# A change to a kernel

A Trainium2 kernel in raw Bass. Each change is traced through the code before it is run; then its result is given, and at the end why.

## The inputs

From the reference program:

~~~python
D_MODEL = 1024
BATCH = 1
SEQ = 512
DEPTH = 2
CONV_WIDTH = 3
HEAD_DIM = 64
N_HEADS = D_MODEL // HEAD_DIM
N_KV_GROUPS = 4
HEADS_PER_GROUP = N_HEADS // N_KV_GROUPS
N_BRANCH = 3
N_KV_SLOTS = 2 * N_BRANCH
CMP_BLOCK = 32
CMP_STRIDE = 16
CMP_HIDDEN = 256
SLC_BLOCK = 64
N_SELECT = 16
WINDOW = 512
Q_BLOCK = 128
FORCE_BONUS = 1000.0
ROPE_THETA = 10000.0
N_GROUPS = 4
EXPERTS_PER_GROUP = 8
N_EXPERTS = N_GROUPS * EXPERTS_PER_GROUP
TOP_K_INNER = 2
D_EXPERT = D_MODEL // 2
DISPATCH_ROWS = 256
RMS_EPS = 1e-6
kernel_name = 'hybrid_shortconv_nsa_hmoe'
_drawn_inputs = setup_inputs
def setup_inputs(seed: int = 0) -> dict:
    key = jax.random.key(seed)
    ks = iter(jax.random.split(key, 32))
    f32 = jnp.float32
    def nrm(shape, scale):
        return jax.random.normal(next(ks), shape, f32) * scale
    d = D_MODEL
    n_a = DEPTH // 2
    n_b = DEPTH - n_a
    gd = N_KV_GROUPS * HEAD_DIM
    qd = N_HEADS * HEAD_DIM
    cin = CMP_BLOCK * HEAD_DIM
    return {
        'x': nrm((BATCH, SEQ, d), 1.0),
        'positions': jnp.tile(jnp.arange(SEQ, dtype=jnp.int32)[None, :], (BATCH, 1)),
        'norm_mix': 1.0 + nrm((DEPTH, d), 0.02),
        'norm_ffn': 1.0 + nrm((DEPTH, d), 0.02),
        'conv_w_in': nrm((n_a, d, 3 * d), d ** -0.5),
        'conv_w': nrm((n_a, CONV_WIDTH, d), CONV_WIDTH ** -0.5),
        'conv_w_out': nrm((n_a, d, d), d ** -0.5),
        'norm_kv': 1.0 + nrm((d,), 0.02),
        'w_kv': nrm((d, N_KV_SLOTS * gd), d ** -0.5),
        'cmp_pos_k': nrm((CMP_BLOCK, HEAD_DIM), 0.1),
        'cmp_w1_k': nrm((cin, CMP_HIDDEN), cin ** -0.5),
        'cmp_w2_k': nrm((CMP_HIDDEN, HEAD_DIM), CMP_HIDDEN ** -0.5),
        'cmp_pos_v': nrm((CMP_BLOCK, HEAD_DIM), 0.1),
        'cmp_w1_v': nrm((cin, CMP_HIDDEN), cin ** -0.5),
        'cmp_w2_v': nrm((CMP_HIDDEN, HEAD_DIM), CMP_HIDDEN ** -0.5),
        'attn_w_in': nrm((n_b, d, qd + N_BRANCH * N_HEADS), d ** -0.5),
        'attn_w_out': nrm((n_b, qd, d), qd ** -0.5),
        'router_group_w': nrm((DEPTH, d, N_GROUPS), d ** -0.5),
        'router_group_b': nrm((DEPTH, N_GROUPS), 0.01),
        'router_expert_w': nrm((DEPTH, d, N_EXPERTS), d ** -0.5),
        'router_expert_b': nrm((DEPTH, N_EXPERTS), 0.01),
        'expert_w_gate': nrm((DEPTH, N_EXPERTS, d, D_EXPERT), d ** -0.5),
        'expert_w_up': nrm((DEPTH, N_EXPERTS, d, D_EXPERT), d ** -0.5),
        'expert_w_down': nrm((DEPTH, N_EXPERTS, D_EXPERT, d), D_EXPERT ** -0.5),
        'norm_final': 1.0 + nrm((d,), 0.02),
    }
def setup_inputs(seed=0):
    import zlib
    import numpy as np
    out = dict(_drawn_inputs(seed))
    spreads = {}
    factors = {'norm_kv': 6.137,
     'cmp_pos_k': 6.974,
     'router_group_b': 24.514,
     'norm_final': 8.478,
     'cmp_pos_v': 6.065}
    for name, (base, spread) in spreads.items():
        noise = np.random.default_rng([zlib.crc32(name.encode()), seed]).standard_normal(out[name].shape)
        drawn = base * np.exp(spread * noise) if base else spread * noise
        out[name] = __import__('jax').numpy.asarray(drawn.astype(out[name].dtype))
    for name, factor in factors.items():
        out[name] = (out[name] * factor).astype(out[name].dtype)
    return out
~~~

## The kernel

This version passes the check below. Parts that the changes do not touch are left out, as marked.

~~~python
import math
from contextlib import ExitStack
import concourse.bass as bass
from concourse import mybir
ALU = mybir.AluOpType
ACT = mybir.ActivationFunctionType
AX = mybir.AxisListType
F32 = mybir.dt.float32
F32R = mybir.dt.float32r
BF16 = mybir.dt.bfloat16
I32 = mybir.dt.int32
U32 = mybir.dt.uint32
P = 128
S = 512
D = 1024
NT = S // P
NK = D // P
EPS = 1e-6
NEG = -1e30
HD = 64
NH = 16
NG = 4
HPG = NH // NG
NBR = 3
CMP = 32
STRIDE = 16
NCMP = (S - CMP) // STRIDE + 1
NBLK = 32
HID = 256
NJ = CMP // 2
SCALE = HD ** -0.5
MAGIC = 12582912.0
# ... lines 33 to 35 left out
G = 4
EPG = 8
E = G * EPG
F = D // 2
KF = F // P
C = 64
N_OVF = 2 * S // C
# ... lines 43 to 46 left out
NR = 18
ORDER = ((0, 1, 2, 3, 4, 5, 6, 7, 12, 13, 14, 15, 8, 9, 10, 11, 16, 17),
# ... lines 49 to 52 left out
GS = PAIR * C
HK = NK // 2
NCH = E + N_OVF
NTK = 2 * NT
class Chain:
    def __init__(self, eng, sem, base=0):
        self.eng, self.sem, self.n, self.base = eng, sem, 0, base
    def step(self, ins):
        self.n += 1
        ins.then_inc(self.sem, 1)
        self.eng.wait_ge(self.sem, self.base + self.n)
class Mem:
    pass
def program(nc, a, out):
    with ExitStack() as ctx:
        m = Mem()
        m.a, m.out = a, out
        def sb(name, shape, dt=F32):
            return ctx.enter_context(nc.sbuf_tensor(name, shape, dt))
        def sem(name):
            return ctx.enter_context(nc.semaphore(name))
# ... lines 74 to 80 left out
        m.ident = sb("ident", [P, P])
        m.identb = sb("identb", [P, P], BF16)
        m.before = sb("before", [P, P], BF16)
        m.ones = sb("ones", [P, P], BF16)
        m.iota = sb("iota", [P, S])
# ... lines 86 to 89 left out
        m.part = sb("part", [P, 1])
# ... lines 91 to 93 left out
        m.banks = ctx.enter_context(nc.psum_tensor("ps", [P, 8, 512], F32))
        m.ps = [m.banks[:, i, :] for i in range(8)]
# ... lines 96 to 122 left out
def moe_memory(nc, m, L, ctx):
    m.load[L] = [m.sem(f"load{L}_{q}") for q in range(NR)]
    m.raw2 = ctx.enter_context(nc.sbuf_tensor(f"raw2_{L}", [P, NR0 - NPIECE, PIECE], F32))
    m.slot = ctx.enter_context(nc.sbuf_tensor(f"m{L}_slot", [P, NT, 2], F32))
def right(nc, ctx, *specs):
    return [ctx.enter_context(nc.sbuf_tensor(name, shape, dt, side="right")) for name, shape, dt in specs]
def overlay(nc, side, *specs):
    with ExitStack() as ctx:
        return [ctx.enter_context(nc.sbuf_tensor(name, shape, dt, side=side)) for name, shape, dt in specs]
# ... lines 132 to 137 left out
def setup(nc, m):
# ... lines 139 to 141 left out
    with nc.Block() as block:
# ... lines 143 to 147 left out
        def _(pool):
            pool.memset(m.ident[:], 0.0).then_inc(filled, 1)
            pool.memset(m.ones[:], 1.0).then_inc(filled, 1)
            pool.iota(m.iota[:], [[1, S]], base=0, channel_multiplier=0,
                      allow_small_or_imprecise_dtypes=True).then_inc(filled, 1)
            pool.iota(m.part[:], [[1, 1]], base=0, channel_multiplier=1,
                      allow_small_or_imprecise_dtypes=True).then_inc(filled, 1)
            pool.wait_ge(filled, 4)
            pool.affine_select(out=m.ident[:], in_=m.ident[:], compare_op=ALU.not_equal, fill=1.0, base=0,
                               pattern=[[-1, P]], channel_multiplier=1).then_inc(filled, 1)
            pool.affine_select(out=m.before[:], in_=m.ones[:], compare_op=ALU.is_gt, fill=0.0, base=0,
                               pattern=[[1, P]], channel_multiplier=-1).then_inc(filled, 1)
            pool.wait_ge(filled, 6)
            pool.tensor_copy(m.identb[:], m.ident[:]).then_inc(m.ready, 1)
            pool.wait_ge(m.ready, 1)
        @block.vector
        def _(dve):
            dve.wait_ge(filled, 4)
            for i in range(NTK):
                c = dve.tensor_scalar(m.token[:, i // 2, i % 2:i % 2 + 1], m.part[:], float(P * (i // 2) + 1), None, ALU.add)
            c.then_inc(m.coded, 1)
            dve.wait_ge(m.coded, 1)
class Norm:
    def __init__(self, m, name, n):
        self.m, self.n = m, n
        self.sq, self.ms, self.rt = m.sem(name + "_squares"), m.sem(name + "_mean"), m.sem(name + "_root")
        self.own, self.xn = m.sem(name + "_own"), m.sem(name + "_normed")
        self.tr = m.sem(name + "_transposed")
# ... lines 176 to 185 left out
    def vector_root(self, dve, t):
        m = self.m
        self.steps = self.steps or Chain(dve, self.own)
        own, ms, rs, tmp = self.steps, m.ss[:, 4 + t:5 + t], m.rstd[:, self.n, t:t + 1], m.ss[:, 8:9]
        dve.wait_ge(self.rt, t + 1)
        own.step(dve.reciprocal(rs, rs))
        own.step(dve.scalar_tensor_tensor(out=tmp, in0=rs, scalar=rs, in1=ms, op0=ALU.mult, op1=ALU.mult))
        own.step(dve.scalar_tensor_tensor(out=rs, in0=tmp, scalar=1.5, in1=rs, op0=ALU.add, op1=ALU.mult))
# ... lines 194 to 196 left out
    def tensor(self, pe, xn):
        for t in range(NT):
            pe.wait_ge(self.xn, t + 1)
            for k in range(NK):
                tr = pe.transpose(self.m.ps[k][:, t * P:(t + 1) * P], xn[:, t, k * P:(k + 1) * P], self.m.ident[:])
                if t == NT - 1:
                    tr.then_inc(self.tr, 1)
def conv_mixer(nc, m, r, hT, u, csb, y):
    a = m.a
    CW = 256
    NCH = D // CW
    with ExitStack() as ctx:
        def sb(name, shape, dt=F32):
            return ctx.enter_context(nc.sbuf_tensor(name, shape, dt))
# ... lines 211 to 220 left out
        s_ev = [m.sem("c_hT_act"), m.sem("c_hT_dve")]
# ... lines 222 to 241 left out
        def _(act):
            act.activation(m.rstd[:, 4, 0:1], m.part[:], ACT.Sqrt)
# ... lines 244 to 247 left out
            for k in range(0, NK, 2):
                act.wait_ge(nrm.tr, k + 1)
                act.activation(hT[:, k, :], m.ps[k][:], ACT.Copy, scale=gain[:, k:k + 1]).then_inc(s_ev[0], 1)
# ... lines 251 to 260 left out
        def _(dve):
# ... lines 262 to 271 left out
            for k in range(1, NK, 2):
                dve.wait_ge(nrm.tr, k + 1)
                dve.tensor_scalar(hT[:, k, :], m.ps[k][:], gain[:, k:k + 1], None, ALU.mult).then_inc(s_ev[1], 1)
# ... lines 275 to 290 left out
        def _(pe):
            nrm.tensor(pe, xn)
            for j in range(NK):
# ... lines 294 to 296 left out
                for i, c in enumerate((1, 2, 0)):
                    pe.wait_ge(s_win[n % 2][c], 16 * (n // 2 + 1))
                    for k in range(NK):
                        if j == 0 and i == 0:
                            pe.wait_ge(s_ev[k % 2], k // 2 + 1)
                        mm = pe.matmul(m.ps[3 * (j % 2) + i][:],
                                       win[:, n % 2, k, c, (j % 2) * P:(j % 2 + 1) * P], hT[:, k, :],
                                       start=(k == 0), stop=(k == NK - 1))
                    mm.then_inc(s_proj, 1)
            pe.wait_ge(s_wout, 16)
            pe.wait_ge(s_gated, NK)
            r.tensor(pe, gated, wout)
PIECES = (("expert_w_gate", 0), ("expert_w_up", 0), ("expert_w_gate", 1), ("expert_w_up", 1),
          ("expert_w_down", 0), ("expert_w_down", 1))
def ring(m, L, p):
    slot = ORDER[L][p % NR]
    if slot >= NR0:
        return m.raw3[:, slot - NR0, :]
    return m.raw[:, slot, :] if slot < NPIECE else m.raw2[:, slot - NPIECE, :]
def load_piece(sp, m, L, p, e):
    name, half = PIECES[p % NPIECE]
    rows = "e (h p k) n -> h e p (k n)" if name == "expert_w_down" else "e (p h k) n -> h e p (k n)"
    w = m.a[name][L].rearrange(rows, p=P, h=2)[half]
    w = w[e] if isinstance(e, int) else w[bass.ds(e, 1)].rearrange("e p n -> (e p) n")
    sp.dma_start(ring(m, L, p), w).then_inc(m.load[L][p % NR], 16)
def prefetch(sp, m, L, pieces):
    for p in pieces:
        load_piece(sp, m, L, p, p // NPIECE)
def by_k(x):
    return x.rearrange("p (q k) -> p k q", k=NK)
def by_k_out(x):
    return x.rearrange("p (k q) -> p k q", k=NK)
class Router:
    def __init__(self, nc, m, L, keep, tmp):
        self.nc, self.m, self.L = nc, m, L
        def sb(ctx, name, shape, dt=F32):
            side = "right" if ctx is keep else "left"
            return ctx.enter_context(nc.sbuf_tensor(f"r{L}_{name}", shape, dt, side=side))
        def sem(name):
            return m.sem(f"r{L}_{name}")
        self.wr, self.bias, self.lg = sb(tmp, "wr", [P, NK, NL]), sb(tmp, "bias", [P, NL]), sb(tmp, "lg", [P, NL])
        self.el, self.t32, self.falling = sb(tmp, "el", [P, E]), sb(tmp, "t32", [P, E]), sb(tmp, "falling", [P, E])
        self.oh, self.slot = sb(tmp, "oh", [P, 2, NT, E]), sb(tmp, "slot", [P, NT, E])
        self.late, self.gain = sb(tmp, "late", [P, NT, E]), sb(tmp, "gain", [P, NK])
        self.gp = sb(keep, "gp", [P, NK])
        self.inc = sb(keep, "inc", [P, E])
        self.gl, self.gexp = sb(keep, "gl", [P, NT, G]), sb(keep, "gexp", [P, NT, G])
        self.top = sb(keep, "top", [P, 2, NT])
        self.w = sb(keep, "w", [P, 4, NT])
        self.tabf = sb(keep, "tabf", [1, N_OVF + 1])
        self.rhot, self.chot, self.ctok, self.cwts = overlay(
            nc, "right", (f"r{L}_rhot", [P, NTK, C], F32R), (f"r{L}_chot", [P, NTK, NCH], F32),
            (f"r{L}_ctok", [P, NTK, NCH], F32R), (f"r{L}_cwts", [P, NTK, NCH], F32))
        self.coded = sb(keep, "coded", [P, NTK * (C + 3 * NCH)])
        self.idx, self.tok = sb(keep, "idx", [P, NCH // PAIR], U32), sb(keep, "tok", [P, NCH])
        self.rows = sb(keep, "rows", [P, 2, D])
        self.pos, self.col = sb(tmp, "pos", [P, 2, NTK]), sb(tmp, "col", [P, NCH])
        self.far = sb(tmp, "far", [P, NCH])
# ... lines 355 to 361 stand in the diff
        self.s_sq, self.s_ms, self.s_rt, self.s_xn = sem("squares"), sem("mean"), sem("root"), sem("normed")
        self.s_tr, self.s_ev = [sem("turned_low"), sem("turned_high")], [sem("hT_act"), sem("hT_dve")]
        self.s_wg = sem("weights_scaled")
        self.s_lg, self.s_one, self.s_rank, self.s_slots = sem("logits"), sem("onehot"), sem("ranks"), sem("slots_ready")
        self.s_ge, self.s_e = sem("exp_ready"), sem("exp_done")
        self.s_hot, self.s_tok, self.s_idx = sem("places_coded"), sem("tokens_found"), sem("indices")
        self.s_out, self.s_rows, self.s_zero = [sem("x_out_even"), sem("x_out_odd")], [sem("rows_even"), sem("rows_odd")], sem("rows_zeroed")
        self.s_cw, self.s_root = sem("weights_coded"), sem("rms_inverted")
        self.s_w, self.s_gb, self.s_own, self.s_own2 = sem("weights_in"), sem("gain_in"), sem("own"), sem("own_tail")
        self.s_table, self.s_places = sem("overflow_table"), sem("places_read")
        self.n = 1 + 2 * L
    def work(self, place):
        half = NK * S // 2
        self.xn = place[:, 0:half].rearrange("p (b d) -> p b d", b=2)
        self.hT = place[:, half:2 * half].rearrange("p (b k q) -> p b k q", b=2, k=NK)
    def sync_weights(self, sp):
        a, L = self.m.a, self.L
        with self.nc.allow_non_contiguous_dma(reason="router weights are 1% of the bytes"):
            sp.dma_start(self.wr[:, :, 0:G], a["router_group_w"][L].rearrange("(k p) g -> p k g", p=P)).then_inc(self.s_w, 16)
            sp.dma_start(self.wr[:, :, G:], a["router_expert_w"][L].rearrange("(k p) g -> p k g", p=P)).then_inc(self.s_w, 16)
            sp.dma_start(self.gp[:], a["norm_ffn"][L].rearrange("(p k) -> p k", k=NK)).then_inc(self.s_gb, 16)
            sp.dma_start(self.gain[:], a["norm_ffn"][L].rearrange("(k p) -> p k", p=P)).then_inc(self.s_w, 16)
            sp.dma_start(self.bias[:, 0:G], a["router_group_b"][L:L + 1, :].broadcast_to([P, G])).then_inc(self.s_w, 16)
            sp.dma_start(self.bias[:, G:], a["router_expert_b"][L:L + 1, :].broadcast_to([P, E])).then_inc(self.s_w, 16)
# ... lines 386 to 411 stand in the diff
                if t2 == t:
# ... lines 413 to 422 stand in the diff
                    if k == NK - 1:
                        mm.then_inc(self.s_o, 1)
                    if k == 1 and h == 0 and t:
                        turn(t - 1, 1)
                    if k == 1 and h == 1:
                        turn(t, 0)
                if h == 0 and t:
                    logits(t - 1, 1)
# ... lines 431 to 438 stand in the diff
                           start=(t == 0), stop=(t == NT - 1))
        mm.then_inc(self.s_rank, 1)
        pe.wait_ge(self.s_hot, 1)
        self.tensor_table(pe, m.ps[4], self.rhot[:], self.ctok[:], 1).then_inc(self.s_tok, 1)
    def tensor_table(self, pe, bank, rows, cols, halves):
        for i in range(NTK):
            for u in range(halves):
                mm = pe.matmul(bank[u * C:(u + 1) * C, 0:NCH], rows[:, i, :], cols[:, i, :],
                               start=(i == 0), stop=(i == NTK - 1))
        return mm
# ... lines 449 to 455 stand in the diff
            act.wait_ge(self.s_ms, t + 1)
            act.activation(m.rstd[:, self.n, t:t + 1], m.ss[:, 4 + t:5 + t], ACT.Sqrt, scale=-2.0).then_inc(self.s_rt, 1)
        def moved(t):
            act.wait_ge(self.s_tr[0], t + 1)
            if t >= 2:
                act.wait_ge(self.s_lg, t - 1)
            act.activation(self.hT[:, t % 2, 0:4, :].rearrange("p k q -> p (k q)"), m.ps[4][:], ACT.Copy
                           ).then_inc(self.s_ev[0], 1)
        def normed(t):
            act.wait_ge(self.s_root, t + 1)
            act.activation(by_k_out(self.xn[:, t % 2, :]), by_k(m.x[:, t, :]), ACT.Copy,
                           scale=m.rstd[:, self.n, t:t + 1]).then_inc(self.s_xn, 1)
        for t in range(NT):
            moved(t)
            squares(t)
            normed(t)
        act.wait_ge(self.s_ge, 1)
        act.activation(self.gexp[:], self.gl[:], ACT.Exp).then_inc(self.s_e, 1)
        act.activation(self.w[:, 1, :], self.w[:, 0, :], ACT.Exp).then_inc(self.s_e, 1)
    def first_rows(self, pool):
        pool.wait_ge(self.s_o, 1)
        pool.memset(self.rows[:], 0.0).then_inc(self.s_zero, 1)
        pool.wait_ge(self.s_zero, 1)
    def gather(self, pool, q):
        pool.indirect_dma_start(out=self.rows[:, q % 2, :], out_offset=None, in_=self.m.rows_x[self.L][:, :],
                                in_offset=bass.IndirectOffsetOnAxis(ap=self.idx[:, q:q + 1], axis=0),
                                bounds_check=S - 1, oob_is_err=False).then_inc(self.s_rows[q % 2], 16)
# ... lines 483 to 492 stand in the diff
            dve.tensor_scalar(ms, m.ss[:, t:t + 1], -0.5 / D, -0.5 * EPS, ALU.mult, ALU.add).then_inc(self.s_ms, 1)
            dve.wait_ge(self.s_rt, t + 1)
            own.step(dve.reciprocal(rs, rs))
# ... lines 496 to 506 stand in the diff
                                              op0=ALU.is_equal, op1=ALU.mult))
            own.step(dve.tensor_reduce(self.c1[:, 0:1], scratch, AX.X, ALU.max))
        def choose(t):
            dve.wait_ge(self.s_lg, t + 1)
            own.step(dve.scalar_tensor_tensor(out=self.lg[:], in0=m.ps[6][:, t * NL:(t + 1) * NL],
                                              scalar=m.rstd[:, self.n, t:t + 1], in1=self.bias[:],
                                              op0=ALU.mult, op1=ALU.add))
            gl, neg = self.lg[:, 0:G], self.t4[:, 1, :]
            first_max(gl, G, self.c1[:, 1:2], self.t4[:, 0, :])
            own.step(dve.tensor_scalar(neg, self.t4[:, 0, :], self.c1[:, 0:1], NEG, ALU.not_equal, ALU.mult))
# ... lines 517 to 523 stand in the diff
                if k == 0:
# ... lines 525 to 536 stand in the diff
                              ).then_inc(self.s_wg, 1)
            dve.wait_ge(self.s_wg, 1)
        def slots():
            rank = m.ps[7][:, 0:NT * E].rearrange("p (t e) -> p t e", t=NT)
            cnt = m.ps[7][:, NT * E:(NT + 1) * E]
            ovn, begin = self.ovn[:], self.begin[:]
            def each(x):
# ... lines 544 to 559 stand in the diff
            own.step(c)
            dve.tensor_reduce(m.slot[:].rearrange("p t k -> p k t"), self.oh[:], AX.X, ALU.add).then_inc(self.s_slots, 1)
            dve.wait_ge(self.s_slots, 1)
        def table():
            slot = m.slot[:].rearrange("p t k -> p (t k)")
            col, row = self.pos[:, 0], self.pos[:, 1]
            own.step(dve.tensor_scalar(col, slot, 0.5 - C / 2, MAGIC * C, ALU.add, ALU.add))
            own.step(dve.tensor_scalar(col, col, MAGIC * C, None, ALU.subtract))
            own.step(dve.tensor_tensor(row, slot, col, ALU.subtract))
            dve.tensor_tensor(self.chot[:], self.col[:].unsqueeze(1).broadcast_to([P, NTK, NCH]),
                              col.unsqueeze(2).broadcast_to([P, NTK, NCH]), ALU.is_equal).then_inc(self.s_own, 1)
            own.n += 1
            own.step(dve.tensor_tensor(self.rhot[:], m.iota[:, 0:C].unsqueeze(1).broadcast_to([P, NTK, C]),
                                       row.unsqueeze(2).broadcast_to([P, NTK, C]), ALU.is_equal))
            dve.tensor_tensor(self.ctok[:], self.chot[:], m.token[:].rearrange("p t k -> p (t k)").unsqueeze(2)
                              .broadcast_to([P, NTK, NCH]), ALU.mult).then_inc(self.s_hot, 1)
            found = m.ps[4][0:C, 0:NCH]
            far = self.far[0:C, :]
            dve.wait_ge(self.s_tok, 1)
            own.step(dve.tensor_scalar(far, found, 0.5, FAR, ALU.is_lt, ALU.mult))
            for u in range(PAIR):
                dve.scalar_tensor_tensor(out=self.idx[u * C:(u + 1) * C, :], in0=found[:, u::PAIR], scalar=-1.0,
                                         in1=far[:, u::PAIR], op0=ALU.add, op1=ALU.add).then_inc(self.s_idx, 1)
        constants()
        for t in range(NT):
            add(t, 0)
            if t:
# ... lines 587 to 595 stand in the diff
        choose(NT - 1)
        slots()
        table()
    def vector_tail(self, dve):
        m, w = self.m, self.w
        own = Chain(dve, self.s_own2)
        dve.wait_ge(self.s_e, 2)
        own.step(dve.tensor_reduce(w[:, 2, :], self.gexp[:], AX.X, ALU.add))
        own.step(dve.tensor_scalar(w[:, 3, :], w[:, 1, :], 1.0, None, ALU.add))
        own.step(dve.tensor_tensor(w[:, 2, :], w[:, 2, :], w[:, 3, :], ALU.mult))
        own.step(dve.reciprocal(m.wts[:, :, 0], w[:, 2, :]))
# ... lines 607 to 612 stand in the diff
        own.step(dve.tensor_reduce(self.tabf[:, 1:], self.tab, AX.X, ALU.add))
        own.step(dve.tensor_scalar(self.tabf[:], self.tabf[:], float(E - 1), None, ALU.min))
        own.step(dve.tensor_copy(m.ovf_e[:], self.tabf[:]))
        dve.tensor_copy(m.novf[:], self.inc[0:1, E - 1:E]).then_inc(self.s_table, 1)
        for u in range(2):
            own.step(dve.tensor_scalar(self.tok[u * C:(u + 1) * C, :], m.ps[4][0:C, 0:NCH], 1.0, None, ALU.subtract))
        dve.nop().then_inc(self.s_places, 1)
def may_wait(eng, s, v):
    if not isinstance(v, int) or v > 0:
        eng.wait_ge(s, v)
def experts(nc, m, L, r):
    with ExitStack() as ctx:
        def sb(name, shape, dt=F32):
            return ctx.enter_context(nc.sbuf_tensor(f"e{L}_{name}", shape, dt))
        def sem(name):
            return m.sem(f"e{L}_{name}")
        m.raw3 = sb("raw3", [P, NR - NR0, PIECE])
        rows = r.rows
        xT = sb("xT", [P, 2, NK, GS])
        r.tab = xT[0:1, 0, :, :].rearrange("p k s -> p (k s)")[:, 0:N_OVF * E].rearrange("p (j e) -> p j e", e=E)
        sg_hid = sb("sg_hid", [P, F])
        hid, sg = sg_hid[0:C, :], sg_hid[C:P, :]
        hT = sb("hT", [P, KF, C])
        yhi, ylo = sb("yhi", [P, NY, 512], F32R), sb("ylo", [P, NY, 512], F32R)
        pick = sb("pick", [P, PAIR, S], F32R)
        wtab = sb("wtab", [P, NCH])
        gb = r.coded[:, 0:D]
        s_xt, s_xev = sem("x_transposed"), sem("x_evicted")
        s_used = sem("weights_used")
        s_sg, s_hid = sem("silu"), sem("hidden")
        s_ht, s_hev = sem("h_transposed"), sem("h_evicted")
        s_wt, s_wtab = sem("weight_table"), sem("weight_table_copied")
        s_yhi, s_ylo, s_pick = sem("y_high"), sem("y_low"), sem("picked")
        s_comb, s_add = sem("combined"), sem("added")
        s_last, s_sum = sem("last_combined"), sem("last_added")
        s_gb, s_y, s_out = sem("gain_in"), sem("scaled"), sem("out")
        s_olo, s_end_hi, s_end_lo = sem("overflow_low"), sem("end_high"), sem("end_low")
        ps_gu, ps_h, ps_y, ps_t = m.ps[0], m.ps[3], m.ps[4], m.ps[6]
        ps_c = ((m.ps[1], m.ps[2]), (m.ps[5], m.ps[7]))
        load = m.load[L]
        wait = may_wait
        nrm = Norm(m, f"e{L}_next", 4 if L else 2)
        next_xn = m.qr[:].rearrange("p k s -> p (k s)").rearrange("p (t d) -> p t d", t=NT)
        LAST = 4 * (E // PAIR - 1)
        def y_place(c):
            return min(c, E - 1) % NY
        def pick_place(c):
            return min(c, E - 1) % PAIR
        def pending(c):
            return (E - 2, E - 1) if c == E else (c - 1,)
        def picked(c):
            return E + 3 + 2 * (c - E)
        def turn_bank(n):
            return m.ps[7] if n == 1 else ps_t
        def pe_turn(pe, n):
            q, h = n // 2, n % 2
            pe.wait_ge(r.s_rows[q % 2], 16 * (q // 2 + 1))
            wait(pe, s_xev, n if n != 1 else 0)
            for k in range(HK):
                tr = pe.transpose(turn_bank(n)[:, k * GS:(k + 1) * GS], rows[:, q % 2, (h * HK + k) * P:(h * HK + k + 1) * P],
                                  m.ident[:])
            tr.then_inc(s_xt, 1)
        def pe_gate_up(pe, c):
            q, u = c // PAIR, c % PAIR
            wait(pe, s_hid, c)
            for b in range(2):
# ... lines 679 to 682 left out
                for kk in range(4):
                    k = 4 * b + kk
                    for i, p in enumerate(pieces):
                        mm = pe.matmul(ps_gu[C - C * i:2 * C - C * i, :], xT[:, q % 2, k, u * C:(u + 1) * C],
                                       ring(m, L, p)[:, kk * F:(kk + 1) * F], start=(k == 0), stop=(k == NK - 1))
                        if kk == 3:
                            mm.then_inc(s_used, 1)
        def pe_transpose(pe, c):
            wait(pe, s_hid, c + 1)
            wait(pe, s_hev, c)
            for i in range(KF):
                h, kk = i // 2, i % 2
                tr = pe.transpose(ps_h[:, i * C:(i + 1) * C], hid[:, h * (F // 2) + kk:(h + 1) * (F // 2):2],
                                  m.ident[0:C, 0:C])
            tr.then_inc(s_ht, 1)
        def pe_down(pe, c):
# ... lines 699 to 703 left out
            for h in range(2):
                p = NPIECE * c + 4 + h
                wait(pe, load[p % NR], p // NR * 16 + 16)
                for kk in range(2):
                    for n in range(2):
                        mm = pe.matmul(ps_y[n * C:(n + 1) * C, :], hT[:, 2 * h + kk, :],
                                       ring(m, L, p)[:, kk * D + n * 512:kk * D + (n + 1) * 512],
                                       start=(h == 0 and kk == 0), stop=(h == 1 and kk == 1))
                mm.then_inc(s_used, 1)
        def pe_products(pe, c, parts, t, banks, first, done=None):
            for part in parts:
                for n in range(2):
                    half, last = slice(n * C, (n + 1) * C), part is ylo and done is not None
                    mm = pe.matmul(banks[n][:], pick[half, pick_place(c), t * P:(t + 1) * P],
                                   part[half, y_place(c), :], start=(first and part is yhi), stop=last)
                    if last:
                        mm.then_inc(done, 1)
# ... lines 721 to 757 left out
        def act_step(act, c):
            wait(act, s_used, c * NPIECE + 4)
            wait(act, s_hid, c)
            act.activation(sg, ps_gu[C:2 * C, :], ACT.Silu).then_inc(s_sg, 1)
# ... lines 762 to 776 left out
        def dve_pick(dve, c):
            if PAIR <= c < E:
                dve.wait_ge(s_comb, 8 * (c // PAIR))
            dve.tensor_scalar(pick[:, pick_place(c), :], m.iota[:], r.tok[:, c:c + 1], None, ALU.is_equal
                              ).then_inc(s_pick, 1)
        def dve_end_place(dve, c):
            dve.wait_ge(s_comb, 2 * LAST + 8 * (c - E + 1))
            dve_pick(dve, c)
            if c == E:
                dve.tensor_scalar(pick[:, pick_place(E - 2), :], m.iota[:], -1.0, None, ALU.is_equal).then_inc(s_pick, 1)
# ... lines 787 to 798 left out
        def dve_low(dve, c, done):
            w = min(c, E - 1)
            dve.scalar_tensor_tensor(out=ylo[:, y_place(c), :], in0=ps_y[:], scalar=wtab[:, w:w + 1],
                                     in1=yhi[:, y_place(c), :].bitcast(F32), op0=ALU.mult, op1=ALU.subtract
                                     ).then_inc(done, 1)
        def dve_sum(dve, t, n, bank, done):
            x = m.x[:, t, n * 512:(n + 1) * 512]
            return dve.tensor_tensor(x, x, bank[:], ALU.add).then_inc(done, 1)
# ... lines 807 to 810 left out
        def dve_step(dve, c):
# ... lines 812 to 816 left out
            dve.tensor_tensor(hid, sg, ps_gu[0:C, :], ALU.mult).then_inc(s_hid, 1)
# ... lines 818 to 828 left out
            dve.tensor_copy(hT[:].rearrange("p k c -> p (k c)"), ps_h[:, 0:KF * C]).then_inc(s_hev, 1)
# ... lines 830 to 853 left out
            def step(c):
                e = c
                if c >= E:
                    e = sp.value_load(m.ovf_e[0:1, c - E + 1:c - E + 2], min_val=0, max_val=E - 1)
                for p in range(NPIECE * c, NPIECE * (c + 1)):
                    if p >= NR:
                        sp.wait_ge(s_used, p - NR + 1)
                        load_piece(sp, m, L, p, e)
# ... lines 862 to 890 left out
        def _(act):
# ... lines 892 to 895 left out
            act.activation(m.rstd[:, 5, 0:1], m.part[:], ACT.Sqrt)
# ... lines 897 to 977 left out
def shared_kv(nc, m, ctx):
    a = m.a
    NF = 4 + 4 + 8
    NB = NG * NCMP
    def keep(name, shape, dt=F32):
        return ctx.enter_context(nc.sbuf_tensor("a_" + name, shape, dt))
# ... lines 984 to 986 left out
    with ExitStack() as tmp:
        def sb(name, shape, dt=F32):
            return tmp.enter_context(nc.sbuf_tensor("b_" + name, shape, dt))
# ... lines 990 to 1006 left out
        hT = cv_flat[:, 2 * S:2 * S + 4 * NB].rearrange("p (i k n) -> p i k n", i=2, k=2)
        pc = two_flat[:, 0:2 * S].rearrange("p (b n c) -> p b n c", b=2, c=NBLK)
        pcT = two_flat[:, 2 * S:4 * S].rearrange("p (b q) -> p b q", b=2)
        FB, VB, SB, PB = (7, 0, 1), (3, 6), (3, 5), (2, 4)
        BANK_G, BANK_T = 4, 6
        HB = (5, 6)
# ... lines 1013 to 1020 left out
        s_tr, s_hT, s_out, s_kc = m.sem("z_tr"), m.sem("z_hT"), m.sem("z_out"), m.sem("z_kc")
        s_csc, s_cmx, s_cex, s_cpn = (m.sem("t_cmp_" + n) for n in ("scores", "shifted", "exp", "scaled"))
        s_ctr, s_cT, s_cpv, s_co = (m.sem("t_cmp_" + n) for n in ("tr", "pT", "pv", "out"))
# ... lines 1024 to 1028 left out
        block = tmp.enter_context(nc.Block())
# ... lines 1030 to 1054 left out
        def _(pool):
# ... lines 1056 to 1060 left out
            pool.affine_select(out=m.causal[:], in_=m.causal[:], compare_op=ALU.is_ge, fill=-NEG, base=0,
                               pattern=[[-1, P]], channel_multiplier=1).then_inc(s_mask, 1)
            for t in range(NT):
                pool.affine_select(out=cmask[:, t, :], in_=cmask[:, t, :], compare_op=ALU.is_ge, fill=NEG,
                                   base=t * P - (CMP - 1), pattern=[[-STRIDE, NBLK]],
                                   channel_multiplier=1).then_inc(s_mask, 1)
        @block.scalar
        def _(act):
# ... lines 1069 to 1075 left out
            def rotated(i):
                j, bank = i - 4, m.ps[FB[i % 3]]
# ... lines 1078 to 1080 left out
                act.activation(rotated_source(i), bank[:], ACT.Copy).then_inc(s_raw, 1)
                if j >= 2:
                    act.wait_ge(s_rot, j - 1)
                for o in range(4):
                    sw = act.activation(prod[32 * o:32 * o + 32, j % 2, 1, :], bank[32 * (o ^ 1):32 * (o ^ 1) + 32, :],
# ... lines 1086 to 1138 left out
        def _(dve):
# ... lines 1140 to 1145 left out
            def angles():
# ... lines 1147 to 1150 left out
                own.step(dve.tensor_scalar(a1, a0, 1.0 / (2 * PI), MAGIC, ALU.mult, ALU.add))
                own.step(dve.tensor_scalar(a1, a1, MAGIC, None, ALU.subtract))
# ... lines 1153 to 1227 left out
            def hidden_turned(i):
                dve.wait_ge(s_tr, i + 1)
                dve.tensor_copy(hT[:, i], m.ps[HB[i]][:, 0:2 * NB].rearrange("p (k n) -> p k n", k=2)).then_inc(s_hT, 1)
# ... lines 1231 to 1243 left out
            def cmp_shift(g):
# ... lines 1245 to 1259 left out
                dve.tensor_tensor(p, p, per_head(mxs), ALU.subtract).then_inc(s_cmx, 1)
# ... lines 1261 to 1310 left out
        def _(pe):
            def feature(i):
# ... lines 1313 to 1322 left out
                for k in range(NK):
# ... lines 1324 to 1327 left out
                    mm = pe.matmul(m.ps[FB[i % 3]][:], wk[:, n % 2, k, (i % 2) * P:(i % 2 + 1) * P], h[:, k, :],
                                   start=(k == 0), stop=(k == NK - 1))
                mm.then_inc(s_feat, 1)
            def gate_products():
                pe.wait_ge(s_wg, 16)
                for t in range(NT):
                    for k in range(NK):
                        mm = pe.matmul(m.ps[BANK_G][:, t * NH * NBR:(t + 1) * NH * NBR], hq[:, k, t * P:(t + 1) * P],
                                       wg[:, k, :], start=(k == 0), stop=(k == NK - 1))
                mm.then_inc(s_gate, 1)
            def hidden(i):
                pe.wait_ge(s_w1[i], 16)
                pe.wait_ge(s_blk, i + 1)
                for j in range(NJ):
                    mm = pe.matmul(m.ps[HB[i]][0:NB, 0:HID], blk[:, i, j].rearrange("p g c -> p (g c)"), w1[i][:, j, :],
                                   start=(j == 0), stop=(j == NJ - 1))
                mm.then_inc(s_hid, 1)
            def hidden_turn(i):
                pe.wait_ge(s_gelu, i + 1)
                for k in range(2):
                    tr = pe.transpose(m.ps[HB[i]][:, k * NB:(k + 1) * NB], hid[0:NB, i, k * P:(k + 1) * P],
                                      m.ident[0:NB, 0:NB])
                tr.then_inc(s_tr, 1)
            def keys():
                pe.wait_ge(s_z, 64)
                pe.wait_ge(s_hT, 1)
                for k in range(2):
                    mm = pe.matmul(m.ps[SB[0]][0:64, 0:NB], w2[:, 0, k, :], hT[:, 0, k, :], start=(k == 0), stop=(k == 1))
                mm.then_inc(s_out, 1)
            def values_compressed():
                pe.wait_ge(s_hT, 2)
                for g in range(NG):
                    for k in range(2):
                        mm = pe.matmul(m.ps[PB[0]][0:NCMP, g * HD:(g + 1) * HD], hT[:, 1, k, g * NCMP:(g + 1) * NCMP],
                                       w2[:, 1, k, :], start=(k == 0), stop=(k == 1))
                mm.then_inc(s_out, 1)
            def cmp_scores(g):
# ... lines 1365 to 1369 left out
                for t in range(NT):
                    for h in range(HPG):
                        rows = slice(64 * (h % 2), 64 * (h % 2) + 64)
                        c = (2 * t + h // 2) * NBLK
                        mm = pe.matmul(m.ps[SB[h % 2]][:, c:c + NBLK], m.q[rows, 2 * g + h // 2, t * P:(t + 1) * P],
                                       kc[rows, g, :], start=True, stop=True)
                        if t == NT - 1 and h >= 2:
                            mm.then_inc(s_csc, 1)
            def cmp_turn(g):
# ... lines 1379 to 1383 left out
                for t in range(NT):
                    tr = pe.transpose(m.ps[BANK_T][:, t * P:(t + 1) * P],
                                      pc[:, g % 2, t * HPG:(t + 1) * HPG, :].rearrange("p h c -> p (h c)"), m.ident[:])
                tr.then_inc(s_ctr, 1)
            def cmp_product(g):
# ... lines 1389 to 1395 left out
                for pair in range(2):
                    mm = pe.matmul(m.ps[PB[pair]][:], vc[:, g, pair, :], pcT[:, g % 2, :], start=True, stop=True)
                mm.then_inc(s_cpv, 1)
            def token_major(t):
# ... lines 1400 to 1405 left out
                for k in range(NK):
                    mm = pe.matmul(m.ps[VB[t % 2]][:].rearrange("p (b c) -> p b c", b=2), hkv[:, k, t * P:(t + 1) * P],
                                   wv[:, :, k, :], start=(k == 0), stop=(k == NK - 1))
                mm.then_inc(s_tok, 1)
# ... lines 1410 to 1443 left out
def attention(nc, m, r):
    a = m.a
    with ExitStack() as ctx:
        def sb(name, shape, dt=F32):
            return ctx.enter_context(nc.sbuf_tensor("t_" + name, shape, dt))
        oT = m.q
        wout = m.raw[:, 2:6, :].rearrange("p q (j n) -> p (q j) n", n=D)
        NB = 4
# ... lines 1452 to 1456 left out
        TB, OB = (4, 5), (6, 7)
        s_wo = m.sem("t_wout_in")
        s_sc, s_mn, s_ex, s_factor = m.sem("t_scores"), m.sem("t_min"), m.sem("t_exp"), m.sem("t_factor")
        s_scaled, s_tr, s_pv, s_oT = m.sem("t_scaled"), m.sem("t_tr"), m.sem("t_pv"), m.sem("t_oT")
# ... lines 1461 to 1463 left out
        before = [sum(t + 1 for t, g, b in steps[:i]) for i in range(len(steps) + 1)]
# ... lines 1465 to 1470 left out
        def bank(n):
# ... lines 1472 to 1485 left out
        def _(pe):
            def scores(i, pair):
# ... lines 1488 to 1491 left out
                for h in (2 * pair, 2 * pair + 1):
                    rows = slice(64 * (h % 2), 64 * (h % 2) + 64)
                    mm = pe.matmul(m.ps[h][:, 0:n], m.qr[rows, (g * HPG + h) // 2, t * P:(t + 1) * P],
                                   m.kT[rows, b, g, 0:n], start=True, stop=t >= MASK_T)
                    if t >= MASK_T:
                        mm.then_inc(s_sc, 1)
# ... lines 1498 to 1501 left out
            def values(i, half):
                for j in half_of(i, half):
# ... lines 1504 to 1506 left out
                    for h in range(HPG):
# ... lines 1508 to 1510 left out
                        tr = pe.transpose(bank(n)[:, c:c + P], pr[:, i % NB, h, j * P:(j + 1) * P], m.ident[:])
                    tr.then_inc(s_tr, 1)
            def product(i, half):
# ... lines 1514 to 1517 left out
                for j in half_of(i, half):
                    wait_moved(pe, before[i] + j)
                    for odd in range(2):
                        mm = pe.matmul(m.ps[OB[o % 2]][HD * odd:HD * odd + HD, 0:2 * P],
                                       m.v[:, j, b, g, :], prT[:, i % NB, j, odd * 2 * P:(odd + 1) * 2 * P],
                                       start=(b == 0 and j == 0), stop=(b == N_SHARED - 1 and j == t))
                    if j == t:
                        mm.then_inc(s_pv, 1)
# ... lines 1526 to 1536 left out
        def move(eng, name, copy, i, half):
            if i >= NB and half == 0:
                eng.wait_ge(s_pv, i - NB + 1)
            for j in half_of(i, half):
                n = before[i] + j
                if mover[n] == name:
                    eng.wait_ge(s_tr, n + 1)
                    copy(prT[:, i % NB, j, :], bank(n)[:]).then_inc(s_prT[name], 1)
# ... lines 1545 to 1587 left out
        def _(act):
            def exps(i, pair):
                if i >= NB and pair == 0:
                    act.wait_ge(s_tr, before[i - NB + 1])
# ... lines 1592 to 1621 left out
~~~

## The check

Each version is built for the chip and then run in the instruction-level simulator with its race detector on. The run must end, and the outputs must be finite and agree with the reference within bounds. A version can fail by a data race, a semaphore race, a deadlock, NaN or inf, wrong values, a read of memory that it has not written, or a refusal by the build. The simulator fills memory that was never written with NaN and refuses most reads of bytes that still belong to an earlier tile.

## Change 1, to the kernel above

~~~diff
--- before.py
+++ after.py
@@ -355,7 +355,7 @@
         self.both = sb(tmp, "both", [P, NT, E], BF16)
         self.t4 = sb(tmp, "t4", [P, 2, G])
         self.c1 = sb(tmp, "c1", [P, 4])
-        self.one, self.base = sb(tmp, "one", [P, E]), sb(tmp, "base", [P, 2, E])
+        self.one, self.base = sb(tmp, "one", [P, E]), sb(tmp, "base", [P, E])
         self.ovn, self.begin = sb(tmp, "ovn", [P, E]), sb(tmp, "begin", [P, E])
         self.nsum = sb(tmp, "nsum", [P, 1])
         self.s_o, self.s_res = sem("out"), sem("res")
@@ -386,26 +386,29 @@
     def sync_ring(self, sp):
         for t in range(NT):
             if t == NT - 1:
-                sp.wait_ge(self.s_o, 2 * NT)
+                sp.wait_ge(self.s_o, 2 * NT + 1)
                 prefetch(sp, self.m, self.L, range(8, 12))
             sp.wait_ge(self.s_xn, t + 1)
             sp.dma_start(self.m.rows_x[self.L][t * P:(t + 1) * P, :], self.xn[:, t % 2, :]).then_inc(self.s_out[t % 2], 16)
     def tensor(self, pe, feats, w):
         m = self.m
-        def turn(t, h):
-            pe.wait_ge(self.s_res, 2 * t + h + 1)
-            pe.wait_ge(self.s_ev[h], t)
-            for k in range(4 * h, 4 * h + 4):
+        def turn(t, h, part=None):
+            first, n = (4 * h, 4) if part is None else (4 * h + 2 * part, 2)
+            pe.wait_ge(self.s_res, 2 * t + h + 1 + (part or 0))
+            if not part:
+                pe.wait_ge(self.s_ev[h], t)
+            for k in range(first, first + n):
                 tr = pe.transpose(m.ps[4 + h][:, k % 4 * P:(k % 4 + 1) * P], m.x[:, t, k * P:(k + 1) * P], m.ident[:])
             tr.then_inc(self.s_tr[h], 1)
-        def logits(t, h):
+        def logits(t, h, part=None):
             if t == 0:
                 pe.wait_ge(self.s_wg, 1)
-            pe.wait_ge(self.s_ev[h], t + 1)
-            for k in range(4 * h, 4 * h + 4):
+            first, n = (4 * h, 4) if part is None else (4 * h + 2 * part, 2)
+            pe.wait_ge(self.s_ev[h], t + 1 + (part or 0))
+            for k in range(first, first + n):
                 mm = pe.matmul(m.ps[6][:, t * NL:(t + 1) * NL], self.hT[:, t % 2, k, :], self.wr[:, k, :],
                                start=(k == 0), stop=(k == NK - 1))
-            if h:
+            if h and part != 0:
                 mm.then_inc(self.s_lg, 1)
         def rank(t):
             for t2 in range(t + 1):
@@ -413,10 +416,24 @@
                     pe.wait_ge(self.s_one, t + 1)
                 pe.matmul(m.ps[7][:, t * E:(t + 1) * E], (m.before if t2 == t else m.ones)[:],
                           self.both[:, t2, :], start=(t2 == 0), stop=(t2 == t))
+        def quarters(t):
+            for part in range(2):
+                c = 512 + 256 * part
+                for k in range(NK):
+                    mm = pe.matmul(m.ps[2 * (t % 2) + 1][:, 256 * part:256 * part + 256], feats[:, k, t * P:(t + 1) * P],
+                                   w[:, k, c:c + 256], start=(k == 0), stop=(k == NK - 1))
+                    if part == 0 and k == 3:
+                        turn(t, 0)
+                    if part == 1 and k == 3:
+                        turn(t, 1, 0)
+                mm.then_inc(self.s_o, 1)
         for t in range(NT):
             for h in range(2):
                 if t >= 2:
                     pe.wait_ge(self.s_res, 2 * (t - 2) + h + 1)
+                if t == NT - 1 and h == 1:
+                    quarters(t)
+                    continue
                 for k in range(NK):
                     mm = pe.matmul(m.ps[2 * (t % 2) + h][:], feats[:, k, t * P:(t + 1) * P],
                                    w[:, k, h * 512:(h + 1) * 512], start=(k == 0), stop=(k == NK - 1))
@@ -431,8 +448,9 @@
             if t:
                 rank(t - 1)
             logits(t, 0)
-        turn(NT - 1, 1)
-        logits(NT - 1, 1)
+        logits(NT - 1, 1, 0)
+        turn(NT - 1, 1, 1)
+        logits(NT - 1, 1, 1)
         rank(NT - 1)
         for t in range(NT):
             mm = pe.matmul(m.ps[7][:, NT * E:(NT + 1) * E], m.ones[:], self.both[:, t, :],
@@ -449,7 +467,7 @@
     def scalar(self, act):
         m = self.m
         def squares(t):
-            act.wait_ge(self.s_res, 2 * t + 2)
+            act.wait_ge(self.s_res, 2 * t + 2 + (t == NT - 1))
             if t >= 2:
                 act.wait_ge(self.s_out[t % 2], 16 * (t // 2))
             act.activation(self.xn[:, t % 2, :], m.x[:, t, :], ACT.Square, accum_out=m.ss[:, t:t + 1]).then_inc(self.s_sq, 1)
@@ -483,10 +501,11 @@
     def vector(self, dve):
         m = self.m
         own = Chain(dve, self.s_own)
-        def add(t, h):
-            dve.wait_ge(self.s_o, 2 * t + h + 1)
-            x = m.x[:, t, h * 512:(h + 1) * 512]
-            dve.tensor_tensor(x, x, m.ps[2 * (t % 2) + h][:], ALU.add).then_inc(self.s_res, 1)
+        def add(t, h, part=None):
+            first, n = (0, 512) if part is None else (256 * part, 256)
+            dve.wait_ge(self.s_o, 2 * t + h + 1 + (part or 0))
+            x = m.x[:, t, h * 512 + first:h * 512 + first + n]
+            dve.tensor_tensor(x, x, m.ps[2 * (t % 2) + h][:, first:first + n], ALU.add).then_inc(self.s_res, 1)
         def root(t):
             ms, rs, tmp = m.ss[:, 4 + t:5 + t], m.rstd[:, self.n, t:t + 1], self.nsum[:]
             dve.wait_ge(self.s_sq, t + 1)
@@ -496,11 +515,13 @@
             own.step(dve.scalar_tensor_tensor(out=tmp, in0=rs, scalar=rs, in1=ms, op0=ALU.mult, op1=ALU.mult))
             dve.scalar_tensor_tensor(out=rs, in0=tmp, scalar=1.5, in1=rs, op0=ALU.add, op1=ALU.mult).then_inc(self.s_root, 1)
             dve.wait_ge(self.s_root, t + 1)
-        def moved(t):
-            dve.wait_ge(self.s_tr[1], t + 1)
+        def moved(t, part=None):
+            first, n = (0, 4) if part is None else (2 * part, 2)
+            dve.wait_ge(self.s_tr[1], t + 1 + (part or 0))
             if t >= 2:
                 dve.wait_ge(self.s_lg, t - 1)
-            dve.tensor_copy(self.hT[:, t % 2, 4:8, :].rearrange("p k q -> p (k q)"), m.ps[5][:]).then_inc(self.s_ev[1], 1)
+            dve.tensor_copy(self.hT[:, t % 2, 4 + first:4 + first + n, :].rearrange("p k q -> p (k q)"),
+                            m.ps[5][:, first * P:(first + n) * P]).then_inc(self.s_ev[1], 1)
         def first_max(vals, n, top, scratch):
             own.step(dve.tensor_reduce(top, vals, AX.X, ALU.max))
             own.step(dve.scalar_tensor_tensor(out=scratch, in0=vals, scalar=top, in1=self.falling[:, 0:n],
@@ -517,7 +538,6 @@
             own.step(dve.tensor_tensor(self.el[:].rearrange("p (g e) -> p g e", g=G),
                                        self.lg[:, G:].rearrange("p (g e) -> p g e", g=G),
                                        neg.unsqueeze(2).broadcast_to([P, G, EPG]), ALU.add))
-            own.step(dve.tensor_scalar(self.gl[:, t, :], gl, self.c1[:, 1:2], None, ALU.subtract))
             for k in range(2):
                 first_max(self.el[:], E, self.top[:, k, t:t + 1], self.t32[:])
                 own.step(dve.tensor_scalar(self.oh[:, k, t, :], self.t32[:], self.c1[:, 0:1], None, ALU.is_equal))
@@ -525,12 +545,12 @@
                     own.step(dve.scalar_tensor_tensor(out=self.el[:], in0=self.oh[:, 0, t, :], scalar=NEG, in1=self.el[:],
                                                       op0=ALU.mult, op1=ALU.add))
             dve.tensor_tensor(self.both[:, t, :], self.oh[:, 0, t, :], self.oh[:, 1, t, :], ALU.add).then_inc(self.s_one, 1)
+            own.step(dve.tensor_scalar(self.gl[:, t, :], gl, self.c1[:, 1:2], None, ALU.subtract))
         def constants():
             own.step(dve.tensor_scalar(self.falling[:], m.iota[:, 0:E], -1.0, 64.0, ALU.mult, ALU.add))
-            own.step(dve.memset(self.one[:], 1.0))
+            own.step(dve.memset(self.one[:], -float(C)))
             own.step(dve.tensor_scalar(self.col[:], m.iota[:, 0:NCH], float(C), None, ALU.mult))
-            own.step(dve.tensor_scalar(self.base[:, 0, :], m.iota[:, 0:E], float(C), None, ALU.mult))
-            own.step(dve.tensor_scalar(self.base[:, 1, :], m.iota[:, 0:E], -float(C), float(C * E - C), ALU.mult, ALU.add))
+            own.step(dve.tensor_scalar(self.base[:], m.iota[:, 0:E], float(C), None, ALU.mult))
         def scaled_weights():
             dve.wait_ge(self.s_w, 80)
             dve.tensor_tensor(self.wr[:], self.wr[:], self.gain[:].unsqueeze(2).broadcast_to([P, NK, NL]), ALU.mult
@@ -544,16 +564,13 @@
                 return x.unsqueeze(1).broadcast_to([P, NT, E])
             dve.tensor_tensor(self.w[:, 0, :], self.top[:, 1, :], self.top[:, 0, :], ALU.subtract).then_inc(self.s_ge, 1)
             dve.wait_ge(self.s_rank, 1)
-            own.step(dve.tensor_scalar(ovn, cnt, -(C / 2 + 0.5), 1.0 / C, ALU.add, ALU.mult))
-            own.step(dve.tensor_scalar(ovn, ovn, MAGIC, None, ALU.add))
-            own.step(dve.tensor_scalar(ovn, ovn, MAGIC, 0.0, ALU.subtract, ALU.max))
-            own.step(dve.tensor_tensor_scan(self.inc[:], self.one[:], ovn, 0.0, ALU.mult, ALU.add))
+            own.step(dve.tensor_scalar(ovn, cnt, -(C / 2 + 0.5), MAGIC * C, ALU.add, ALU.add))
+            own.step(dve.tensor_scalar(ovn, ovn, MAGIC * C, 0.0, ALU.subtract, ALU.max))
+            own.step(dve.tensor_tensor_scan(self.inc[:], self.one[:], ovn, float(C * E), ALU.add, ALU.add))
             own.step(dve.tensor_tensor(begin, self.inc[:], ovn, ALU.subtract))
-            own.step(dve.scalar_tensor_tensor(out=begin, in0=begin, scalar=float(C), in1=self.base[:, 1, :],
-                                              op0=ALU.mult, op1=ALU.add))
             own.step(dve.scalar_tensor_tensor(out=self.late[:], in0=rank, scalar=float(C) - 0.5, in1=each(begin),
                                               op0=ALU.is_gt, op1=ALU.mult))
-            own.step(dve.tensor_tensor(self.slot[:], rank, each(self.base[:, 0, :]), ALU.add))
+            own.step(dve.tensor_tensor(self.slot[:], rank, each(self.base[:]), ALU.add))
             own.step(dve.tensor_tensor(self.slot[:], self.slot[:], self.late[:], ALU.add))
             for k in range(2):
                 c = dve.tensor_tensor(self.oh[:, k], self.slot[:], self.oh[:, k], ALU.mult)
@@ -587,9 +604,12 @@
                 choose(t - 1)
             else:
                 scaled_weights()
-            add(t, 1)
-            if t == NT - 1:
-                moved(t)
+            if t < NT - 1:
+                add(t, 1)
+            else:
+                for part in range(2):
+                    add(t, 1, part)
+                    moved(t, part)
             root(t)
             if t < NT - 1:
                 moved(t)
@@ -607,6 +627,8 @@
         own.step(dve.tensor_tensor(m.wts[:, :, 1], m.wts[:, :, 0], w[:, 1, :], ALU.mult))
         dve.tensor_tensor(self.cwts[:], self.chot[:], m.wts[:].rearrange("p t k -> p (t k)").unsqueeze(2)
                           .broadcast_to([P, NTK, NCH]), ALU.mult).then_inc(self.s_cw, 1)
+        own.step(dve.tensor_scalar(self.inc[:], self.inc[:], 1.0 / C, float(1 - E), ALU.mult, ALU.add))
+        own.step(dve.tensor_tensor(self.inc[:], self.inc[:], m.iota[:, 0:E], ALU.add))
         own.step(dve.tensor_tensor(self.tab, self.inc[0:1, :].unsqueeze(1).broadcast_to([1, N_OVF, E]),
                                    m.iota[0:1, 0:N_OVF].unsqueeze(2).broadcast_to([1, N_OVF, E]), ALU.is_le))
         own.step(dve.memset(self.tabf[:, 0:1], float(E - 1)))
~~~

### Trace

1. Diff by hunk.
   - `base` shrinks from `[P, 2, E]` to `[P, E]` (tmp SBUF).
   - `sync_ring`: the last wait on `s_o` goes from 8 to 9.
   - `turn` and `logits` take a `part`: banks 4, 5, 6; semaphores `s_res`, `s_ev`, `s_tr`, `s_lg`.
   - `quarters`: the last half (t=3, h=1) becomes two 256-column groups in `m.ps[3]`, each incrementing `s_o`.
   - PE tail: `logits(3,1,0)`, `turn(3,1,1)`, `logits(3,1,1)`.
   - `squares`: the last `s_res` wait is raised by one.
   - `add` and `moved` on Vector take a `part`.
   - The `gl` write moves after `both`; `one` becomes -64; `base[:, 1]` is dropped.
   - `slots`: overflow counts are kept times C, and the scan uses add/add with initial C*E.
   - `vector_tail`: two operations turn `inc` back into a count.

2. `s_o` counts. Trips t=0..2 give 6, (3,0) gives 7, and `quarters` gives 8 and 9. `add(3,0)` waits for 7, `add(3,1,0)` for 6+1+1+0=8, and `add(3,1,1)` for 9. `sp.wait_ge(self.s_o, 2 * NT + 1)` is 9. The counts agree.

3. `s_res` counts. Six come from t=0..2, then 7, 8, 9. `turn(3,0)` waits for 7, `turn(3,1,0)` for 8, `turn(3,1,1)` for 9. `squares(3)` waits for 6+2+1=9, so the Square over all of `m.x[:, 3, :]` follows both quarter adds. For t=1 the wait is 4, as before.

4. `s_tr[1]` and `s_ev[1]`. After t=2 both are 3. `turn(3,1,0)` makes `s_tr[1]` 4, `moved(3,0)` waits for 4 and makes `s_ev[1]` 4, `logits(3,1,0)` waits for 4. `turn(3,1,1)` makes 5, `moved(3,1)` waits for 5, `logits(3,1,1)` waits for 5. `s_lg` becomes 4 only at part 1, through `if h and part != 0`. The `hT` slot 1 is reused under `dve.wait_ge(self.s_lg, t - 1)` = 2, after `logits(1,1)`.

5. Can the engines lock? On PE, `logits(2,1)` follows (3,0), then `quarters` begins. Its `turn(3,0)` needs `s_res` 7, from `add(3,0)`, which needs only `s_o` 7. `add(3,1,0)` needs 8, incremented at the end of part 0, before `turn(3,1,0)` is reached in part 1. Vector's `choose(2)` needs `s_lg` 3, already issued. `moved(3,0)` needs `turn(3,1,0)`, which needs `s_ev[1]` 3 from `moved(2)`. Then `rank(2)` needs `s_one` 3 from `choose(2)`; `logits(3,0)` needs ACT's `moved(3)`, fed by `turn(3,0)`. Finally `add(3,1,1)` needs 9, and `moved(3,1)` needs `turn(3,1,1)`. No cycle is present.

6. Bank 5 is now written and read in halves. Can `turn(3,1,1)`, which skips the `s_ev` wait, write columns 256:512 while Vector reads 0:256 in `moved(3,0)`? PE has already passed `pe.wait_ge(self.s_ev[h], t + 1 + (part or 0))` = 4 in `logits(3,1,0)`, and 4 is the completion of `moved(3,0)`. Closed.

7. Bank 6. `logits(3,0)` starts a new column group there. The previous read, by `choose(2)`, is complete when `rank(2)` passes `s_one` 3, and `rank(t - 1)` comes earlier on PE. Closed. The three accumulating pieces for t=3 keep one `start` at k=0; transposes between them go to bank 5, whose written bits are separate.

8. Bank 3. Both groups of `quarters` write `m.ps[2 * (t % 2) + 1]`, which for t=3 is `m.ps[3]`: part 0 columns 0:256, part 1 columns 256:512. `mm.then_inc(self.s_o, 1)` after part 0 makes `s_o` 8, and that releases Vector's `dve.tensor_tensor(x, x, m.ps[2 * (t % 2) + h][:, first:first + n], ALU.add)`, a read of bank 3 columns 0:256 on all 128 partitions. What holds PE back from part 1 meanwhile? The matmuls k=0, 1, 2, 3 of part 1 follow directly, with no wait. The first wait is `turn(t, 1, 0)`, placed after the k=3 matmul, for `s_res` 8. Only k=4..7 are ordered after Vector's read.

9. Are those two accesses a conflict, the columns being disjoint? The Trainium skill's page on PSUM states that a TensorE write and a VectorE read on one bank and the same 32-partition quadrant at once raise `PSUM_COLLISION`, disjoint columns included, and asks for ordering by bank and quadrant. All four quadrants are shared here. The old code incremented `s_o` once, after the last write to the bank, so its read had no later writer of that trip.

10. Could some other edge order them? Vector runs `choose(2)` before `add(3,1,0)`, so it may arrive late, when PE has finished k=3 and stands at `turn(3,1,0)`. That is timing only: neither `choose(2)` nor its waits depend on part 1. `s_lg` 3 comes from before `quarters`, so Vector may already be waiting when `s_o` becomes 8. The pair stays unordered.

11. Does part 1's `start=True` damage part 0? It clears the written bits of bank 3, not data. Part 0's accumulation is finished, so its values stand.

12. Slot arithmetic. `MAGIC * C` = 805306368 lies between 2^29 and 2^30, where fp32 spacing is 64, so cnt-32.5 is rounded to a multiple of 64. cnt=64 gives 31.5 and 0; 65 gives 32.5 and 64; 128 gives 95.5 and 64; 0 gives -64, clamped to 0. With `one` = -64 and initial 2048, `inc[e]` = 2048 - 64(e+1) + 64*cum(e). Subtracting `ovn` gives the old `begin`, 64*(cum before e) + 1984 - 64e. `vector_tail` forms inc/64 - 31 + e = cum(e), before `tab` and `novf` read it. `own.step` waits after each operation. All values are exact in fp32.

13. `gl` move. `first_max(self.el[:], ...)` writes its result to `c1[:, 0:1]`, so `c1[:, 1:2]` keeps the group maximum, and `lg` is untouched until the next `choose`. `self.gl` is finished before `s_ge` is raised, since `own.step` waits. Closed.

14. Weighing. Counts, progress and arithmetic hold. The one fault is step 8: four TensorE matmuls into bank 3 that nothing orders with VectorE's read of bank 3. It is the first fault met, in the router of the first layer. The remaining doubt is whether the detector counts disjoint columns of one bank as a conflict, or whether `choose(2)` keeps Vector late enough to hide it. The forecast is a failure by a PSUM bank conflict.

Verdict before the run: it fails with a data race (chance of passing: 33 in 100).

### Result

The version failed with a data race.

~~~text
PsumBankConflict: PSUM bank conflict (core 0): DVE READ(ps) and the earlier PE WRITE(ps) both use PSUM bank 3, partitions 0-31, and nothing orders them: the earlier instruction is PE instruction #347 and engine DVE is only synchronized with PE instructions through #343.
Prior Instruction I-1064 :  PE Matmult out=[dt.float32@ps_set+1792:[[4096, 128], [1, 256]]] in=[dt.float32@raw2_0_set+16128:[[20480, 128], [1, 256]], dt.float32@c_gated_set+1920:[[4096, 128], [1, 128]]] start_tensor_calc=False stop_tensor_calc=False tile_size=(128, 128) tile_position=(0, 0) 
Current Instruction I-556 : DVE TensorTensor wait:S[r0_out]>=8 out=[dt.float32@x_res_set+3584:[[4096, 128], [1, 256]]] in=[dt.float32@x_res_set+3584:[[4096, 128], [1, 256]], dt.float32@ps_set+1536:[[4096, 128], [1, 256]]] op=AluOpType.add  update:S[r0_res]++1
~~~

## Trying a fix

Step 8 found this: `ps_set+1792` is part 1's k=3 matmul (PE #347), `ps_set+1536` the `add(3, 1, 0)` released by `r0_out` 8 (through #343). Part 1 needs another bank; bank 1's last read, `add(2, 1)`, precedes PE's passed `s_res` 6.

~~~diff
--- before.py
+++ after.py
@@ -421,5 +421,5 @@
                 c = 512 + 256 * part
                 for k in range(NK):
-                    mm = pe.matmul(m.ps[2 * (t % 2) + 1][:, 256 * part:256 * part + 256], feats[:, k, t * P:(t + 1) * P],
+                    mm = pe.matmul(m.ps[(2 * (t % 2) + 1 + 2 * part) % 4][:, 256 * part:256 * part + 256], feats[:, k, t * P:(t + 1) * P],
                                    w[:, k, c:c + 256], start=(k == 0), stop=(k == NK - 1))
                     if part == 0 and k == 3:
@@ -506,5 +506,6 @@
             dve.wait_ge(self.s_o, 2 * t + h + 1 + (part or 0))
             x = m.x[:, t, h * 512 + first:h * 512 + first + n]
-            dve.tensor_tensor(x, x, m.ps[2 * (t % 2) + h][:, first:first + n], ALU.add).then_inc(self.s_res, 1)
+            bank = m.ps[(2 * (t % 2) + h + 2 * (part or 0)) % 4]
+            dve.tensor_tensor(x, x, bank[:, first:first + n], ALU.add).then_inc(self.s_res, 1)
         def root(t):
             ms, rs, tmp = m.ss[:, 4 + t:5 + t], m.rstd[:, self.n, t:t + 1], self.nsum[:]
~~~

Part 0 stays in bank 3 and part 1 goes to bank 1, for writer and reader alike. `turn(2, 1)` made PE wait for `s_res` 6 before `quarters`, and `turn(3, 1, 1)` waits for 9 before any later use of bank 1. No count, wait or SBUF size changes. The risk left is a second fault in the halves of bank 5, the slot arithmetic or a left-out user of the raised counts; it looks small. Chance of passing: 85 in 100.

The patched version passed the check.

The pass bears out step 8's cause, and that no fault which the checker sees lay behind it; the patched version was not run on a chip. The patch cures the fault: writer and reader of part 1 both move to bank 1. It adds no wait, keeps the quarter-by-quarter overlap, and takes only a second bank for the last half. A wait for `s_res` 8 before part 1 was another place to mend, giving up that overlap.

## Why change 1 failed

The deciding rule is that two engines may not use one PSUM bank and quadrant unordered, even at disjoint columns. The message reports a breach of it and the Trainium skill's PSUM page states it. Before the change, the one `s_o` increment per half came after the bank's last matmul.

A chip is exposed too: that page reports status 1004 and mostly wrong reads when such accesses overlap. Whether `choose(2)` would delay Vector past the overlap was not run.

The trace in hindsight. Step 8 decided it, and step 9 supplied the rule that disjoint columns do not help.

The result settles both doubts of step 14: the checker counts disjoint columns of one bank as a conflict, and `choose(2)` gives no ordering that hides it.

The arithmetic of step 12 recounts correctly: 12582912*64 = 805306368 has fp32 spacing 64, and inc/64 - 31 + e gives the running count. The `s_o`, `s_res`, `s_tr` and `s_ev` counts in steps 2 to 4 also hold. The patched version leaves all of these as they were and passed, as it did with the halves of bank 5 that step 6 closed.

To carry over. When one accumulation group is split so that its first part is read early, check that the next part's matmuls go to another PSUM bank or other quadrants, or wait for that read. Disjoint columns of the same bank and quadrant do not separate two engines.
